# Layer-0 conditioning projection moved to unsplit fp32 column-tiled matmuls, with new weight buffering and a re-timed start-up schedule

A Trainium2 kernel in Tile, reviewed for correctness before it was run.

## The reference

~~~python
import jax, jax.numpy as jnp
from jax import lax
import numpy as np
D_MODEL = 2048
BATCH = 1
SEQ = 256
DEPTH = 2
GRID_W = 64
CTX_LEN = 256
N_BRANCH = 4
BRANCH_W = 512
HEAD_DIM = 64
NA_HEADS = BRANCH_W // HEAD_DIM
NA_WIN_ROWS = 8
NA_WIN_COLS = 16
POOL_SIZES = (2, 4, 8, 16)
POOL_GROUP = BRANCH_W // len(POOL_SIZES)
GQA_Q_HEADS = BRANCH_W // HEAD_DIM
GQA_KV_HEADS = 2
Q_BLOCK = 128
ROPE_THETA = 10000.0
CONV_WIDTH = 31
EPS = 1e-6
PROJ_PARTS = (
    ("a_k", BRANCH_W), ("a_v", BRANCH_W),
    ("c_k", GQA_KV_HEADS * HEAD_DIM), ("c_v", GQA_KV_HEADS * HEAD_DIM),
    ("a_q", BRANCH_W), ("c_q", BRANCH_W),
    ("a_gate", BRANCH_W), ("b_in", BRANCH_W), ("b_gate", BRANCH_W),
    ("c_gate", BRANCH_W), ("d_glu", 2 * BRANCH_W), ("d_gate", BRANCH_W),
    ("merge", N_BRANCH * D_MODEL),
)
KV_COLS = 2 * BRANCH_W + 2 * GQA_KV_HEADS * HEAD_DIM
IN_COLS = sum(w for _, w in PROJ_PARTS)
kernel_name = "hybrid_parallel_gated_diffusion_block"
def split_proj(p):
    out = {}
    off = 0
    for name, w in PROJ_PARTS:
        if off + w > p.shape[-1]:
            break
        out[name] = p[..., off:off + w]
        off += w
    return out
def rms_norm(x, g):
    xf = x.astype(jnp.float32)
    y = xf * lax.rsqrt(jnp.mean(xf * xf, axis=-1, keepdims=True) + EPS)
    return (y * g).astype(x.dtype)
def layer_norm(x, g, b):
    xf = x.astype(jnp.float32)
    mu = jnp.mean(xf, axis=-1, keepdims=True)
    var = jnp.mean(jnp.square(xf - mu), axis=-1, keepdims=True)
    return ((xf - mu) * lax.rsqrt(var + EPS) * g + b).astype(x.dtype)
def modulate(x, g, shift, scale):
    return rms_norm(x, g) * (1 + scale) + shift
def _rope_axis(x, pos):
    half = x.shape[-1] // 2
    freqs = ROPE_THETA ** (-jnp.arange(half, dtype=jnp.float32) / half)
    ang = pos.astype(jnp.float32)[:, None] * freqs[None, :]
    cos = jnp.cos(ang)[:, None, :]
    sin = jnp.sin(ang)[:, None, :]
    xf = x.astype(jnp.float32)
    x1, x2 = xf[..., :half], xf[..., half:]
    return jnp.concatenate([x1 * cos - x2 * sin, x2 * cos + x1 * sin], axis=-1).astype(x.dtype)
def rope_2d(x, rows, cols):
    a = x.shape[-1] // 2
    return jnp.concatenate([_rope_axis(x[..., :a], rows), _rope_axis(x[..., a:], cols)], axis=-1)
def neighbourhood_attention(q, k, v, k_ctx, v_ctx, rpb):
    B, S, H, hd = q.shape
    R = S // GRID_W
    wr = min(NA_WIN_ROWS, R)
    r = jnp.arange(R)
    row_start = jnp.clip(r - wr // 2, 0, R - wr)
    band_rows = row_start[:, None] + jnp.arange(wr)[None, :]
    cq = jnp.arange(GRID_W)
    col_start = jnp.clip(cq - NA_WIN_COLS // 2, 0, GRID_W - NA_WIN_COLS)
    kc = jnp.arange(GRID_W)
    col_ok = (kc[None, :] >= col_start[:, None]) & (kc[None, :] < col_start[:, None] + NA_WIN_COLS)
    row_off = band_rows - r[:, None] + (NA_WIN_ROWS - 1)
    col_off = jnp.clip(kc[None, :] - cq[:, None], -(NA_WIN_COLS - 1), NA_WIN_COLS - 1) + (NA_WIN_COLS - 1)
    bias = rpb[:, row_off[:, None, :, None], col_off[None, :, None, :]].astype(jnp.float32)
    bias = jnp.where(col_ok[None, None, :, None, :], bias, -jnp.inf)
    scale = hd ** -0.5
    qg = q.reshape(B, R, GRID_W, H, hd)
    kg = k.reshape(B, R, GRID_W, H, hd)[:, band_rows]
    vg = v.reshape(B, R, GRID_W, H, hd)[:, band_rows]
    s_band = jnp.einsum('brqhd,brjkhd->bhrqjk', qg, kg).astype(jnp.float32) * scale + bias[None]
    s_ctx = jnp.einsum('brqhd,bchd->bhrqc', qg, k_ctx).astype(jnp.float32) * scale
    nb = wr * GRID_W
    s = jnp.concatenate([s_band.reshape(B, H, R, GRID_W, nb), s_ctx], axis=-1)
    p = jax.nn.softmax(s, axis=-1).astype(v.dtype)
    p_band = p[..., :nb].reshape(B, H, R, GRID_W, wr, GRID_W)
    p_ctx = p[..., nb:]
    o = jnp.einsum('bhrqjk,brjkhd->brqhd', p_band, vg) + jnp.einsum('bhrqc,bchd->brqhd', p_ctx, v_ctx)
    return o.reshape(B, S, H, hd)
def dense_attention(q, k, v):
    B, L, Hq, hd = q.shape
    Hk = k.shape[2]
    qg = q.reshape(B, L, Hk, Hq // Hk, hd)
    s = jnp.einsum('bqkgd,bnkd->bkgqn', qg, k).astype(jnp.float32) * (hd ** -0.5)
    p = jax.nn.softmax(s, axis=-1).astype(v.dtype)
    return jnp.einsum('bkgqn,bnkd->bqkgd', p, v).reshape(B, L, Hq, hd)
def gqa_latent_attention(q, k, v, k_ctx, v_ctx):
    B, S, Hq, hd = q.shape
    k_all = jnp.concatenate([k, k_ctx], axis=1)
    v_all = jnp.concatenate([v, v_ctx], axis=1)
    nblk = S // Q_BLOCK
    qb = jnp.moveaxis(q.reshape(B, nblk, Q_BLOCK, Hq, hd), 1, 0)
    o = lax.map(lambda qi: dense_attention(qi, k_all, v_all), qb)
    return jnp.moveaxis(o, 0, 1).reshape(B, S, Hq, hd)
def multiscale_pool(u, w_pool, pool_scale):
    B, L, W = u.shape
    uf = u.astype(jnp.float32)
    csum = jnp.concatenate([jnp.zeros((B, 1, W), jnp.float32), jnp.cumsum(uf, axis=1)], axis=1)
    t = jnp.arange(L)
    outs = []
    for gi, ksz in enumerate(POOL_SIZES):
        sl = slice(gi * POOL_GROUP, (gi + 1) * POOL_GROUP)
        lo = jnp.clip(t - ksz // 2, 0, L - 1)
        hi = jnp.clip(t + ksz - 1 - ksz // 2, 0, L - 1)
        cg = csum[..., sl]
        mean = (cg[:, hi + 1] - cg[:, lo]) / (hi - lo + 1).astype(jnp.float32)[None, :, None]
        d = (mean - uf[..., sl]).astype(u.dtype)
        outs.append(d @ w_pool[gi])
    return jnp.concatenate(outs, axis=-1) * pool_scale
def conformer_conv(glu_in, conv_w, conv_b, ln_g, ln_b, w_pw):
    a, g = jnp.split(glu_in, 2, axis=-1)
    u = a * jax.nn.sigmoid(g)
    y = lax.conv_general_dilated(
        u, conv_w[:, None, :].astype(u.dtype), window_strides=(1,),
        padding=((CONV_WIDTH // 2, CONV_WIDTH // 2),),
        dimension_numbers=('NWC', 'WIO', 'NWC'), feature_group_count=BRANCH_W) + conv_b
    y = jax.nn.silu(layer_norm(y, ln_g, ln_b))
    return y @ w_pw
def branch_merge(p, o_a, o_b, o_c, o_d, w_branch, w_out):
    outs = (o_a * jax.nn.silu(p['a_gate']), o_b * jax.nn.silu(p['b_gate']),
            o_c * jax.nn.silu(p['c_gate']), o_d * jax.nn.silu(p['d_gate']))
    gates = jax.nn.sigmoid(p['merge'])
    y = 0
    for bi in range(N_BRANCH):
        y = y + gates[..., bi * D_MODEL:(bi + 1) * D_MODEL] * (outs[bi] @ w_branch[bi])
    return y @ w_out
def setup_inputs(seed: int = 0) -> dict:
    key = jax.random.key(seed)
    ks = jax.random.split(key, 24)
    f = jnp.float32
    nrm = lambda k, shape, s: jax.random.normal(k, shape, f) * s
    return {
        "x": nrm(ks[0], (BATCH, SEQ, D_MODEL), 1.0),
        "c": nrm(ks[1], (BATCH, D_MODEL), 1.0),
        "ctx": nrm(ks[2], (BATCH, CTX_LEN, D_MODEL), 1.0),
        "c_ctx": nrm(ks[3], (D_MODEL,), 1.0),
        "w_ada": nrm(ks[4], (DEPTH, D_MODEL, 3 * D_MODEL), D_MODEL ** -0.5),
        "b_ada": nrm(ks[5], (DEPTH, 3 * D_MODEL), 0.01),
        "g_pre": 1.0 + nrm(ks[6], (DEPTH, D_MODEL), 0.05),
        "g_post": 1.0 + nrm(ks[7], (DEPTH, D_MODEL), 0.05),
        "w_in": nrm(ks[8], (DEPTH, D_MODEL, IN_COLS), D_MODEL ** -0.5),
        "na_rpb": nrm(ks[9], (DEPTH, NA_HEADS, 2 * NA_WIN_ROWS - 1, 2 * NA_WIN_COLS - 1), 0.1),
        "pool_w": nrm(ks[10], (DEPTH, len(POOL_SIZES), POOL_GROUP, POOL_GROUP), POOL_GROUP ** -0.5),
        "pool_scale": 1.0 + nrm(ks[11], (DEPTH, BRANCH_W), 0.1),
        "q_norm": 1.0 + nrm(ks[12], (DEPTH, HEAD_DIM), 0.05),
        "k_norm": 1.0 + nrm(ks[13], (DEPTH, HEAD_DIM), 0.05),
        "conv_w": nrm(ks[14], (DEPTH, CONV_WIDTH, BRANCH_W), CONV_WIDTH ** -0.5),
        "conv_b": nrm(ks[15], (DEPTH, BRANCH_W), 0.01),
        "conv_ln_g": 1.0 + nrm(ks[16], (DEPTH, BRANCH_W), 0.05),
        "conv_ln_b": nrm(ks[17], (DEPTH, BRANCH_W), 0.01),
        "conv_pw": nrm(ks[18], (DEPTH, BRANCH_W, BRANCH_W), BRANCH_W ** -0.5),
        "w_branch": nrm(ks[19], (DEPTH, N_BRANCH, BRANCH_W, D_MODEL), BRANCH_W ** -0.5),
        "w_out": nrm(ks[20], (DEPTH, D_MODEL, D_MODEL), D_MODEL ** -0.5),
    }
def reference(x, c, ctx, c_ctx, w_ada, b_ada, g_pre, g_post, w_in, na_rpb, pool_w, pool_scale,
              q_norm, k_norm, conv_w, conv_b, conv_ln_g, conv_ln_b, conv_pw, w_branch, w_out):
    B, S, _ = x.shape
    Cn = ctx.shape[1]
    t = jnp.arange(S)
    rows = t // GRID_W
    cols = t % GRID_W
    hd = HEAD_DIM
    for l in range(DEPTH):
        last = l == DEPTH - 1
        shift, scale, gate = jnp.split(jax.nn.silu(c) @ w_ada[l] + b_ada[l], 3, axis=-1)
        shift_c, scale_c, gate_c = jnp.split(jax.nn.silu(c_ctx) @ w_ada[l] + b_ada[l], 3, axis=-1)
        h = modulate(x, g_pre[l], shift[:, None], scale[:, None])
        hc = modulate(ctx, g_pre[l], shift_c, scale_c)
        p = split_proj(h @ w_in[l])
        pc = split_proj(hc @ (w_in[l, :, :KV_COLS] if last else w_in[l]))
        ka_c = pc['a_k'].reshape(B, Cn, NA_HEADS, hd)
        va_c = pc['a_v'].reshape(B, Cn, NA_HEADS, hd)
        kc_c = rms_norm(pc['c_k'].reshape(B, Cn, GQA_KV_HEADS, hd), k_norm[l])
        vc_c = pc['c_v'].reshape(B, Cn, GQA_KV_HEADS, hd)
        o_a = neighbourhood_attention(p['a_q'].reshape(B, S, NA_HEADS, hd), p['a_k'].reshape(B, S, NA_HEADS, hd),
                                      p['a_v'].reshape(B, S, NA_HEADS, hd), ka_c, va_c, na_rpb[l])
        o_b = multiscale_pool(p['b_in'], pool_w[l], pool_scale[l])
        qc = rope_2d(rms_norm(p['c_q'].reshape(B, S, GQA_Q_HEADS, hd), q_norm[l]), rows, cols)
        kc = rope_2d(rms_norm(p['c_k'].reshape(B, S, GQA_KV_HEADS, hd), k_norm[l]), rows, cols)
        vc = p['c_v'].reshape(B, S, GQA_KV_HEADS, hd)
        o_c = gqa_latent_attention(qc, kc, vc, kc_c, vc_c)
        o_d = conformer_conv(p['d_glu'], conv_w[l], conv_b[l], conv_ln_g[l], conv_ln_b[l], conv_pw[l])
        y = branch_merge(p, o_a.reshape(B, S, BRANCH_W), o_b, o_c.reshape(B, S, BRANCH_W), o_d,
                         w_branch[l], w_out[l])
        x_next = x + gate[:, None] * rms_norm(y, g_post[l])
        if not last:
            o_a_c = dense_attention(pc['a_q'].reshape(B, Cn, NA_HEADS, hd), ka_c, va_c)
            o_b_c = multiscale_pool(pc['b_in'], pool_w[l], pool_scale[l])
            qc_c = rms_norm(pc['c_q'].reshape(B, Cn, GQA_Q_HEADS, hd), q_norm[l])
            o_c_c = dense_attention(qc_c, kc_c, vc_c)
            o_d_c = conformer_conv(pc['d_glu'], conv_w[l], conv_b[l], conv_ln_g[l], conv_ln_b[l], conv_pw[l])
            y_c = branch_merge(pc, o_a_c.reshape(B, Cn, BRANCH_W), o_b_c, o_c_c.reshape(B, Cn, BRANCH_W),
                               o_d_c, w_branch[l], w_out[l])
            ctx = ctx + gate_c * rms_norm(y_c, g_post[l])
        x = x_next
    return x
_drawn_inputs = setup_inputs
def setup_inputs(seed=0):
    import zlib
    import numpy as np
    out = dict(_drawn_inputs(seed))
    spreads = {}
    factors = {'b_ada': 3.121,
     'na_rpb': 8.0,
     'q_norm': 8.0,
     'k_norm': 8.0,
     'conv_b': 8.0,
     'conv_ln_g': 2.957,
     'conv_ln_b': 8.0}
    for name, (base, spread) in spreads.items():
        noise = np.random.default_rng([zlib.crc32(name.encode()), seed]).standard_normal(out[name].shape)
        drawn = base * np.exp(spread * noise) if base else spread * noise
        out[name] = __import__('jax').numpy.asarray(drawn.astype(out[name].dtype))
    for name, factor in factors.items():
        out[name] = (out[name] * factor).astype(out[name].dtype)
    return out
~~~

## The kernel before

This version passed the check below.

Parts that the change does not touch are left out, as marked.

~~~python
from contextlib import ExitStack
from collections import deque
import numpy as np
import concourse.bass as bass
import concourse.tile as tile
from concourse import mybir
from concourse._compat import with_exitstack
F32 = mybir.dt.float32
F32R = mybir.dt.float32r
AF = mybir.ActivationFunctionType
ALU = mybir.AluOpType
AX = mybir.AxisListType
D = 2048
NK = 16
EPS = 1e-6
TAPS = 31
POOLS = (2, 4, 8, 16)
PARTS = (("a_k", 512), ("a_v", 512), ("c_k", 128), ("c_v", 128), ("a_q", 512), ("c_q", 512),
         ("a_gate", 512), ("b_in", 512), ("b_gate", 512), ("c_gate", 512), ("d_glu", 1024),
         ("d_gate", 512), ("merge", 8192))
OFF = {}
_o = 0
# ... lines 23 to 25 left out
KO = ([("b_in", i) for i in range(4)] + [("a_k", i) for i in range(3)],
      [("b_in", i) for i in range(4)] + [("b_gate", i) for i in range(4)])
GLU = [("d_glu", i + 4 * s) for i in range(4) for s in range(2)]
# ... lines 29 to 33 left out
PROJ = ([("a_k", 3)] + _seq("a_q", "a_v", "b_gate", "c_k", "c_v", "c_q", "a_gate", "c_gate",
                                       "d_glu"),
        _seq("d_glu", "a_q", "c_q", "a_k", "a_v", "c_k", "c_v", "a_gate", "c_gate"))
LATE = _seq("d_gate")
ADA_AT = ("a_gate", "c_gate", "d_glu")
CONV_AT = ((2, 2), (0, 12))
MORDER = ((1, 0, 2, 3), (1, 3, 0, 2))
BR = "abcd"
CST = {}
# ... lines 43 to 47 left out
NCST = _o
class Step:
    __slots__ = ("unit", "half", "mm", "post", "pre", "pulls", "again", "cap")
    def __init__(self, unit, half, mm, post=None, pre=None, pulls=("", ""), again=False, cap=1.9):
        self.unit, self.half, self.mm, self.post, self.pre = unit, half, mm, post, pre
        self.pulls, self.again, self.cap = pulls, again, cap
class Unit:
    def __init__(self, src, widths, raw="raw", split="w", keep=False):
        self.src, self.widths, self.keep = src, widths, keep
        self.rpool, self.spool = raw, split
        self.raw = None
        self.hi = {}
        self.lo = {}
class Kernel:
    NU = 73
    NRAW = 3
    NHI, NLO, LOOK = 4, 3, 3
    SLOW = 12
    KEPT = 14
    EARLY = (6, 14)
    def __init__(self, ctx, tc, a, out):
        self.tc, self.nc, self.a, self.out = tc, tc.nc, a, out
        nc = tc.nc
        self.V, self.S, self.T, self.G = nc.vector, nc.scalar, nc.tensor, nc.gpsimd
        pool = lambda n, b, **k: ctx.enter_context(tc.tile_pool(name=n, bufs=b, **k))
        self.cp = pool("const", 1)
        self.rp = pool("raw", self.NRAW)
        self.hp = pool("whi", self.NHI)
        self.lp = pool("wlo", self.NLO)
        self.up = pool("u", self.NU)
# ... lines 78 to 80 left out
        self.prog = []
        self.units = []
        self.side = deque()
        self.back = deque()
# ... lines 85 to 89 left out
    def u(self, p="u", dt=F32):
        return self.up.tile([128, 512], dt, name=self.nm(p), tag="u")
    def us(self, n, T, p="u", dt=F32):
        if T == 512:
            return [self.u(p, dt)[:, :] for _ in range(n)]
        r = []
        while len(r) < n:
            t = self.u(p, dt)
            r += [t[:, 0:256], t[:, 256:512]]
        return r[:n]
    def ps(self, p="p"):
        return self.pp.tile([128, 512], F32, name=self.nm(p), tag="b")
    def sm(self, n):
        return self.sp.tile([128, 64], F32, name=self.nm("sm"), tag="sm")[:, 0:n]
    def const(self, name, w, dt=F32):
        return self.cp.tile([128, w], dt, name=name)
    def defer(self, fn):
        self.dq.append(fn)
    def flush(self):
        q, self.dq = self.dq, []
        for fn in q:
            fn()
    def spend(self, w):
        c = w * 0.00105 + 0.2
        self.spent += c
        if self.spent + c > self.cap:
            self.spent = 0
            return True
        return False
    def split(self, hi, lo, src, lag=False):
        self.S.copy(hi, src)
        sub = lambda: self.V.tensor_tensor(lo, src, hi.bitcast(F32), ALU.subtract)
        self.defer(sub) if lag else sub()
    def mm3(self, out, wh, wl, xh, xl, first, last):
        mm = self.T.matmul
        mm(out, wh, xh, start=first, stop=False)
        mm(out, wh, xl, start=False, stop=False)
        mm(out, wl, xh, start=False, stop=last)
    def cst(self, l, name, i=0, n=1):
        o, _ = CST[name]
        return self.cs[:, l * NCST + o + i:l * NCST + o + i + n]
    def rstd(self, src, n, inv):
        V = self.V
        v, s, r, t = (self.sm(n) for _ in range(4))
        V.tensor_scalar(v, src, inv, EPS, ALU.mult, ALU.add)
        self.S.activation(s, v, AF.Sqrt)
# ... lines 136 to 141 left out
    def tok_sums(self, acc, T, out):
        accs = acc if isinstance(acc, list) else [acc]
        for j in range(T // 128):
            for i, a in enumerate(accs):
                self.T.matmul(out[:, 2 * j:2 * j + 2], a[:, j * 128:(j + 1) * 128], self.ones[:, 0:2],
                              start=i == 0, stop=i == len(accs) - 1)
    def tok_bcast(self, r, T, out, step=2):
        for j in range(T // 128):
            self.T.matmul(out[:, j * 128:(j + 1) * 128], r[:, step * j:step * j + 1].to_broadcast([128, 128]),
                          self.ident, is_transpose=True)
    def add(self, unit, half, mm, **k):
        if unit not in self.units[-2:]:
            self.units.append(unit)
        self.prog.append(Step(unit, half, mm, **k))
    def later(self, d, fn):
        self.later_q.append([self.j + d, fn])
    def pull(self, q):
        i = 0
        while i < len(q):
            try:
                light = next(q[i])
# ... lines 163 to 168 left out
        return i > 0
    def need(self, fn, what):
        n = 0
        if not fn():
            self.flush()
        while not fn():
            assert self.pull(self.side) or self.pull(self.back), what
            self.flush()
            n += 1
        if n:
            self.log.append((self.j, what, n))
    def raw_dma(self, i):
        x = self.units[i]
        n = sum(x.widths)
        x.raw = self.u("raw") if x.rpool == "u" else self.rp.tile([128, 2048], F32, name=self.nm("raw"), tag="raw")
        self.nc.sync.dma_start(x.raw[:, 0:n], x.src)
    def run(self):
        self.log = []
        prog = self.prog
        left = {id(x): len(x.widths) for x in self.units}
        nd, nh, nl, busy = 3, 0, 0, 3
        post = []
        def dmas():
            nonlocal nd, busy
            while nd < len(self.units) and (self.units[nd].rpool == "u" or busy < self.NRAW):
                busy += self.units[nd].rpool != "u"
                self.raw_dma(nd)
                nd += 1
        def ahead(i, n):
            if i >= len(prog) or i > self.j + (self.LOOK if self.j > self.SLOW else 1) or prog[i].unit.raw is None:
                return False
            if prog[i].again or prog[i].unit.spool == "u":
                return True
            return len({(id(p.unit), p.half) for p in prog[self.j:i + 1] if p.unit.spool == "w"}) <= n
        def piece(i, pool, n, dt_op):
            x, h = prog[i].unit, prog[i].half
            w, o = x.widths[h], sum(x.widths[:h])
            if x.spool == "w":
                t = [pool.tile([128, 1024], F32R, name=self.nm(n), tag=n)[:, 0:w]]
            else:
                t = [self.u(n, F32R)[:, 0:512] for _ in range(w // 512)]
            w //= len(t)
            for k, d in enumerate(t):
                dt_op(d, x.raw[:, o + k * w:o + (k + 1) * w], k)
            return t
        def hi_op(i):
            x, h = prog[i].unit, prog[i].half
            if prog[i].again:
                return
            x.hi[h] = piece(i, self.hp, "wh", lambda d, r, k: self.S.copy(d, r))
        def lo_op(i):
            nonlocal busy
            x, h = prog[i].unit, prog[i].half
            if prog[i].again:
                return
            x.lo[h] = piece(i, self.lp, "wl", lambda d, r, k: self.V.tensor_tensor(
                d, r, x.hi[h][k].bitcast(F32), ALU.subtract))
            left[id(x)] -= 1
            if not left[id(x)]:
                busy -= x.rpool != "u"
                dmas()
        self.setup()
        for self.j, st in enumerate(prog):
            self.flush()
            while ahead(nl, self.NLO) or nl <= self.j:
                while nh <= nl or (nh == nl + 1 and ahead(nh, self.NHI)):
                    hi_op(nh)
                    nh += 1
                lo_op(nl)
                nl += 1
            for fn in post:
                fn()
            post = []
            due = [f for f in self.later_q if f[0] <= self.j]
            self.later_q = [f for f in self.later_q if f[0] > self.j]
            for _, fn in due:
                fn()
            if st.pre:
                st.pre()
            hi, lo = st.unit.hi[st.half], st.unit.lo[st.half]
            if st.again or not st.unit.keep:
                del st.unit.hi[st.half], st.unit.lo[st.half]
            if st.unit.spool == "w":
                hi, lo = hi[0], lo[0]
            self.cap = st.cap
            for part in range(2):
                if part:
                    self.flush()
                for c in st.pulls[part]:
                    self.pull(self.side if c == "s" else self.back)
                st.mm(hi, lo, part)
            if st.post:
                post.append(st.post)
        self.flush()
        for fn in post:
            fn()
        self.flush()
        return self.log
    def setup(self):
        nc, a, V, S = self.nc, self.a, self.V, self.S
        self.cs = self.const("cs", 2 * NCST)
        self.ct = self.const("ct", 32)
        self.ident = self.const("ident", 128)
        self.onesr = self.const("onesr", 128, F32R)
        self.ones = self.const("ones", 128)
        self.perm = self.const("perm", 128)
        self.hsum = self.const("hsum", 50, F32R)
        self.row1 = self.const("row1", 32, F32R)
        self.sx = self.const("sx", 8)
        self.zs = self.const("zs", 8)
        self.ab = [self.const(f"ab{l}", 64) for l in range(2)]
        self.gg = [self.const(f"gg{l}", 32) for l in range(2)]
        self.sc = self.const("sc", 32)
        self.sc4 = self.const("sc4", 64, F32R)
        self.hlf = self.const("hlf", 2 * (4 * TAPS + 8))
        nc.sync.dma_start(self.ct, a["cT"])
        self.x = []
        for k in range(NK):
            t = self.u("x")
            nc.sync.dma_start(t, a["xT"][k])
            self.x.append(t)
        for i, n in enumerate(("ident", "cst", "perm")):
            nc.sync.dma_start(self.cs if n == "cst" else getattr(self, n), a[n])
            self.raw_dma(i)
        hsum = self.u("heads")
        nc.sync.dma_start(hsum[:, 0:96], a["hsum"])
        V.memset(self.ones, 1.0)
        th = self.sm(32)
        S.activation(th, self.ct, AF.Tanh, scale=0.5)
        V.scalar_tensor_tensor(self.sc, th, 1.0, self.ct, ALU.add, ALU.mult)
        V.tensor_scalar(self.sc, self.sc, 0.5, None, ALU.mult)
        s4 = self.sc4.rearrange("p (n h) -> p n h", h=2)
        V.tensor_copy(s4[:, :, 0], self.sc)
        V.tensor_tensor(s4[:, :, 1], self.sc, s4[:, :, 0].bitcast(F32), ALU.subtract)
        sq = None
        for k in range(NK):
            t = self.u("sq")
            S.activation(t, self.x[k], AF.Square)
            if k:
                V.tensor_tensor(sq, sq, t, ALU.add)
            else:
                sq = t
        st = {}
        def sums():
            p = st["p"] = self.ps()
            self.tok_sums(sq, 512, p)
        def rstd():
            V.tensor_copy(self.sx, st["p"][:, 0:8])
            st["r"] = self.rstd(self.sx, 8, 1.0 / D)
        def bcast():
            p = st["p"] = self.ps()
            self.tok_bcast(st["r"], 512, p)
        def copy():
            self.R = self.u("R")
            S.copy(self.R, st.pop("p"))
        self.j = 0
        for i, fn in zip((0, 2, 4, 5), (sums, rstd, bcast, copy)):
            self.later(i, fn)
        V.tensor_copy(self.onesr, self.ones)
        self.later(4, lambda: self.setup_consts(hsum))
    def setup_consts(self, hsum):
        V = self.V
        V.tensor_copy(self.hsum, hsum[:, 0:50])
        V.tensor_copy(self.row1, hsum[:, 64:96])
        for l in range(2):
            V.tensor_scalar(self.cst(l, "b_scale", 0, 16), self.cst(l, "b_scale", 0, 16), 1.0, None, ALU.add)
            V.tensor_scalar(self.hlf[:, l * 132:l * 132 + 124], self.cst(l, "conv_w", 0, 124), 0.5, None, ALU.mult)
            V.tensor_scalar(self.hlf[:, l * 132 + 124:l * 132 + 132], self.cst(l, "ln_g", 0, 8), 0.5, None, ALU.mult)
    def mod_cols(self, l, k, scale, shift):
        ab = self.ab[l].rearrange("p (k c s) -> p k c s", c=2, s=2)
        self.V.tensor_scalar(ab[:, k, 0, :], scale, self.cst(l, "b_scale", k), self.cst(l, "g_pre", k),
                             ALU.add, ALU.mult)
        self.V.tensor_scalar(ab[:, k, 1, :], shift, self.cst(l, "b_shift", k), None, ALU.add)
    def modulate(self, l, k, s, out, xn):
        ab = self.ab[l].rearrange("p (k c s) -> p k c s", c=2, s=2)
        self.S.activation(out, xn, AF.Identity, scale=ab[:, k, 0, s:s + 1], bias=ab[:, k, 1, s:s + 1])
    def startup(self):
        V, S, T = self.V, self.S, self.T
        self.hh, self.hl = [None] * NK, [None] * NK
        def build(k):
            xn = self.x[k]
            for s in range(2):
                self.modulate(0, k, s, xn[:, s * 256:(s + 1) * 256], xn[:, s * 256:(s + 1) * 256])
            hi, lo = self.u("hh", F32R), self.u("hl", F32R)
            self.split(hi, lo, xn, lag=True)
            self.hh[k], self.hl[k] = [hi[:, :]], [lo[:, :]]
            self.x[k] = None
        pa = {}
        def ada(g, q, half):
            def mm(hi, lo, i):
                if q == 0 and half == 0 and i == 0:
                    pa[g] = self.ps("pa")
                rb = 4 * q + 2 * half + i
                w = self.sc4[:, 4 * rb:4 * rb + 4]
                T.matmul(pa[g][0:4, :], w, hi[i], start=rb == 0, stop=False)
                T.matmul(pa[g][0:4, :], w, lo[i], start=False, stop=rb == 15)
            return mm
        def ada_post(g):
            def post():
                row = self.u("row")
                S.copy(row[0:4, :], pa.pop(g)[0:4, :])
                def cols():
                    pc = self.ps()
                    for j in range(4):
                        T.matmul(pc[:, 4 * j:4 * j + 4], row[0:4, j * 128:(j + 1) * 128], self.ident[0:4, 0:4],
                                 is_transpose=True)
                    for i in range(2):
                        V.tensor_tensor(self.x[2 * g + i], self.x[2 * g + i], self.R, ALU.mult)
                    def mods():
                        t = self.sm(16)
                        V.tensor_copy(t, pc[:, 0:16])
                        t4 = t.rearrange("p (j s h) -> p j s h", s=2, h=2)
                        V.tensor_tensor(t4[:, :, :, 0], t4[:, :, :, 0], t4[:, :, :, 1], ALU.add)
                        for i in range(2):
                            self.mod_cols(0, 2 * g + i, t4[:, 2 * i, :, 0], t4[:, 2 * i + 1, :, 0])
                    self.defer(mods)
                self.later(1, cols)
                for i in range(2):
                    self.later(2 + i, lambda i=i: build(2 * g + i))
            return post
        pk = {}
        def kout(k, h):
            def mm(hi, lo, part):
                for c in (((0, 1), (2, 3)), ((4, 5), (6,)))[h][part]:
                    if k == 0:
                        pk[c] = self.ps("pk")
                    s = slice((c - 4 * h) * 128, (c - 4 * h + 1) * 128)
                    self.mm3(pk[c], hi[:, s], lo[:, s], self.hh[k][0], self.hl[k][0], k == 0, k == 15)
            return mm
        def kpost():
            for c, (n, i) in enumerate(KO[0]):
                self.store(0, n, i, pk[c])
            self.side.append(self.pool_task(0))
        def add_ada(g, q):
            x = Unit(self.a["ada0"][4 * g + q], [1024, 1024], split="u")
            for half in range(2):
                last = q == 3 and half == 1
                self.add(x, half, ada(g, q, half), post=ada_post(g) if last else None)
        def add_k():
            for k in range(NK):
                for h in range(2):
                    x = Unit(self.a[f"wk0{h}"][k], [512 - 128 * h], raw="u")
                    self.add(x, 0, kout(k, h), post=kpost if k == 15 and h else None)
                    yield
        ks = add_k()
        for g in range(8):
            for q in range(4):
                add_ada(g, q)
                for _ in range((0, 1, 0, 3)[q] if g else 0):
                    next(ks)
        for _ in ks:
            pass
    def store(self, l, n, i, p):
        V, S = self.V, self.S
        L = self.L
        T = L["T"] if n not in ("a_k", "a_v", "c_k", "c_v") else 512
        p = p[:, 0:T]
        if n.endswith("_gate"):
            b = n[0]
            t = self.slot(b + "g", i, T)
            S.activation(t, p, AF.Tanh, scale=0.5)
# ... lines 430 to 443 left out
        else:
            t = self.slot(n, i, T)
            S.copy(t, p)
            L[n, i] = t
    def slot(self, key, i, T, dt=F32):
        L = self.L
# ... lines 450 to 455 left out
    def try_gate(self, b, i):
        L = self.L
# ... lines 458 to 465 left out
    def proj_mm(self, box, xh, xl, T, half, nk=8):
        def mm(hi, lo, part):
            if half == 0 and part == 0:
                box.append(self.ps("pm"))
            XH, XL = xh(), xl()
            for i in range(part * nk // 2, (part + 1) * nk // 2):
                k = half * nk + i
                s = slice(i * 128, (i + 1) * 128)
                o = 0
                n = len(XH[k])
                for e, (ph, pl) in enumerate(zip(XH[k], XL[k])):
                    w = ph.shape[-1]
                    wh, wl = (hi[:, s], lo[:, s]) if not isinstance(hi, list) else (
# ... lines 479 to 481 left out
                    o += w
        return mm
    def pool_task(self, l):
        L, V, S, T = self.L, self.V, self.S, self.T
        W = L["T"]
        ns = W // 256
        pw = self.u("pw")
        self.nc.sync.dma_start(pw, self.a["poolw"][l])
        inv = [self.u("inv") for _ in range(2)]
        for i in range(2):
            self.nc.sync.dma_start(inv[i], self.a["invc"][i])
        ph, pl = self.u("pwh", F32R), self.u("pwl", F32R)
        yield
        self.split(ph, pl, pw, lag=True)
        fins = []
        def tick():
# ... lines 498 to 500 left out
        def finish(g, acc):
            d = {}
            def parts():
                d["h"], d["l"] = self.us(1, W, "dh", F32R)[0], self.us(1, W, "dl", F32R)[0]
                self.split(d["h"], d["l"], acc, lag=True)
            def mm():
                d["p"] = self.ps()[:, 0:W]
                s = slice(g * 128, (g + 1) * 128)
                self.mm3(d["p"], ph[:, s], pl[:, s], d["h"], d["l"], True, True)
            def evac():
                o = self.slot("ob", g, W)
                S.activation(o, d.pop("p"), AF.Copy, scale=self.cst(l, "pool_scale", g))
                self.defer(lambda: self.out_ready("b", g, o))
            return deque([lambda: None, parts, lambda: None, lambda: None, mm, evac])
        self.spent = 0
        for g, ksz in enumerate(POOLS):
            src = L.pop(("b_in", g))
            acc = self.us(1, W, "pacc")[0]
# ... lines 519 to 533 left out
            else:
                V.tensor_tensor(acc, acc, iv, ALU.mult)
            V.tensor_tensor(acc, acc, src, ALU.subtract)
            fins.append(finish(g, acc))
            tick()
            yield
        while any(fins):
            tick()
            yield
    def conv_task(self, l):
        L, V, S, T = self.L, self.V, self.S, self.T
        W = L["T"]
# ... lines 546 to 549 left out
        self.hold = True
        while self.busy:
            self.pull(self.back)
            yield
# ... lines 554 to 577 left out
        th, tl = self.us(1, W, "ch", F32R)[0], self.us(1, W, "cl", F32R)[0]
        self.split(th, tl, t, lag=True)
        yield
        yield
        p = self.ps()[:, 0:W]
        T.matmul(p, self.onesr, th, start=True, stop=False)
        T.matmul(p, self.onesr, tl, start=False, stop=True)
        yield
        for i in range(4):
# ... lines 587 to 598 left out
        yield
        r = self.rstd(p[:, 0:W // 64], W // 64, 1.0 / 512)
        yield
        yield
# ... lines 603 to 607 left out
        for i in range(7):
# ... lines 609 to 615 left out
            if 0 <= i - 3 < 4:
                self.split(sh[i - 3], sl[i - 3], accs[i - 3], lag=True)
                accs[i - 3] = None
            if 0 <= i - 1 < 4:
# ... lines 620 to 623 left out
        L["conv"] = sh, sl
        self.hold = False
    def conv_pw(self, l):
        x = Unit(self.a["convpw"][l], [1024, 1024])
        def mm(half):
            def f(hi, lo, part):
                L = self.L
                W = L["T"]
                c = 2 * half + part
                if c == 0:
                    self.need(lambda: "conv" in L, "conv")
                sh, sl = L["conv"]
                p = L["cp", c] = self.ps()[:, 0:W]
                for k in range(4):
                    s = slice((part * 4 + k) * 128, (part * 4 + k + 1) * 128)
                    self.mm3(p, hi[:, s], lo[:, s], sh[k], sl[k], k == 0, k == 3)
            return f
        def post(half):
            def f():
                L = self.L
# ... lines 644 to 650 left out
        for half in range(2):
            self.add(x, half, mm(half), post=post(half))
    def attn(self, units):
        n = len(units)
        at = lambda i: units[i] if 0 <= i < n else None
        units[0]["prep"][0]()
        yield
        units[0]["prep"][1]()
        yield
        for i in range(n + 3):
# ... lines 661 to 723 left out
    def att_soft(self, x):
        V, S = self.V, self.S
# ... lines 726 to 728 left out
        P = x["P"] = self.us(2, 512 if x["lat"] else 256, "P")
# ... lines 730 to 763 left out
    def att_out(self, x):
# ... lines 765 to 767 left out
        L = self.L
# ... lines 769 to 785 left out
    def units_a(self, l):
        L = self.L
        W = L["T"]
# ... lines 789 to 813 left out
    def attn_c(self, l):
        L, V, S, T = self.L, self.V, self.S, self.T
        W = L["T"]
# ... lines 817 to 826 left out
        def square(i):
# ... lines 828 to 830 left out
            self.split(*sq[i], t, lag=True)
        def sums(i):
            for e, t in enumerate(sq.pop(i)):
                T.matmul(ss[0:10, 0:wd[i]], self.hsum[:, 10 * i:10 * i + 10], t, start=i == 0 and e == 0,
# ... lines 835 to 905 left out
    def ada_task(self, kind):
        V, T = self.V, self.T
# ... lines 908 to 918 left out
        def finish(g, accs):
            parts = []
            def hi():
                for a in accs:
                    parts.append((self.u("ah", F32R), self.u("al", F32R)))
                    self.split(*parts[-1], a, lag=True)
            def sums():
                nonlocal rows
                if rows is None:
# ... lines 928 to 987 left out
    def layer_proj(self, l, parts):
        rate = self.rate
        for n, i in parts:
# ... lines 991 to 997 left out
            T = 512 if kv or l == 0 else 256
# ... lines 999 to 1002 left out
            def pre():
                self.need(lambda: self.ctx_ready, "ctx 1")
            def post(n=n, i=i, box=box):
                self.store(l, n, i, box.pop())
                if (n, i) == (("c_q", 3) if l == 0 else ("c_v", 0)):
# ... lines 1008 to 1016 left out
    def values(self, l, g):
        x = Unit(self.a["wv"][4 * l + g], [1024, 1024])
        def mm(half):
            def f(hi, lo, part):
                L = self.L
# ... lines 1022 to 1031 left out
        def post():
            L = self.L
# ... lines 1034 to 1043 left out
    def layer_merge(self, l):
        T = 512 if l == 0 else 256
        V, S = self.V, self.S
# ... lines 1047 to 1049 left out
        for bi, b in enumerate(MORDER[l]):
# ... lines 1051 to 1053 left out
            def begin(b=b, o=o):
                L = self.L
# ... lines 1056 to 1064 left out
            def branch(f0, o=o, bp=bp):
                def mm(hi, lo, c):
                    p = self.ps("pb")[:, 0:T]
                    for k in range(4):
# ... lines 1069 to 1101 left out
    def tok_mm(self, box, xs, k0):
        def mm(hi, lo, part):
            k = k0 + part
            if k == 0:
# ... lines 1106 to 1112 left out
    def merge_tok(self):
        V, S = self.V, self.S
# ... lines 1115 to 1117 left out
        for bi, b in enumerate(MORDER[1]):
# ... lines 1119 to 1121 left out
            def begin(b=b, o=o):
                L = self.L
# ... lines 1124 to 1131 left out
            def branch(half, q, o=o):
                def mm(hi, lo, part):
                    k = 2 * half + part
                    if k == 0:
# ... lines 1136 to 1189 left out
    def out_tok(self):
        V, S = self.V, self.S
# ... lines 1192 to 1215 left out
    def tail_tok(self):
        V = self.V
# ... lines 1218 to 1226 left out
    def x1_task(self):
# ... lines 1228 to 1240 left out
        self.x1t = r
    def gate_rows(self, row):
        self.ggb = []
        for F in range(4):
# ... lines 1245 to 1253 left out
    def ysplit(self, l, k):
        T = 512 if l == 0 else 256
# ... lines 1256 to 1258 left out
    def layer_out(self, l):
        T = 512 if l == 0 else 256
        S = self.S
# ... lines 1262 to 1333 left out
    def sum_up(self, key, o, t):
        n = t.shape[-1]
        if key in self.sums:
            a = self.sums[key][:, o:o + n]
            self.defer(lambda: self.V.tensor_tensor(a, a, t, ALU.add))
        else:
            self.sums[key] = t
    def tail0(self):
        V, S = self.V, self.S
        self.new_layer(1)
        zg, sums, G = self.zg[0], self.sums, NK // 2
        self.x1 = [None] * G
        self.hh, self.hl = [[] for _ in range(NK)], [[] for _ in range(NK)]
# ... lines 1347 to 1357 left out
        def build(s, g):
# ... lines 1359 to 1362 left out
            hi, lo = self.u("hh", F32R), self.u("hl", F32R)
            self.split(hi, lo, t, lag=True)
            for i in range(2):
                self.hh[2 * g + i].append(hi[:, i * 256:i * 256 + 256])
                self.hl[2 * g + i].append(lo[:, i * 256:i * 256 + 256])
        def lat_task():
            self.need(lambda: "ss1" in self.ada_done, "ada 1")
            for g in range(3):
                self.load_x(g, 0)
            yield
            yield
            p = self.ps()
            self.tok_sums(sums["zz"], 256, p)
            self.tok_sums(sums["xz"], 512, p[:, 4:12])
            r = self.rstd(p[:, 0:4], 4, 1.0 / D)
            t = self.sm(4)
            V.tensor_tensor(t, r, p[:, 8:12], ALU.mult)
            V.scalar_tensor_tensor(t, p[:, 4:8], 2.0, t, ALU.mult, ALU.add)
            V.tensor_tensor(t, t, r, ALU.mult)
            V.tensor_tensor(t, t, self.sx[:, 0:4], ALU.add)
            r2 = self.rstd(t, 4, 1.0 / D)
            yield
            yield
# ... lines 1386 to 1403 left out
        def ctx_task():
            for g in range(2):
                self.load_x(g, 1)
            p = self.ps()
            self.tok_sums(sums["zz"][:, 256:512], 256, p)
            yield
            r = self.rstd(p[:, 0:4], 4, 1.0 / D)
            yield
            yield
            R = self.u("R")[:, 0:256]
            p = self.ps()
            self.tok_bcast(r, 256, p)
            S.copy(R, p[:, 0:256])
            yield
            xs, sq = [], []
# ... lines 1419 to 1432 left out
            yield
            t = self.sm(4)
            S.copy(t, p[:, 4:8])
            V.tensor_tensor(t, t, p[:, 0:4], ALU.add)
            r = self.rstd(t, 4, 1.0 / D)
            yield
            yield
# ... lines 1440 to 1442 left out
            yield
            S.copy(R2, p[:, 0:256])
            yield
            for g in range(G + 1):
# ... lines 1447 to 1452 left out
            self.ctx_ready = True
        self.ctx_ready = self.lat_ready = False
        self.side.append(lat_task())
        self.ctx_task = ctx_task
    def start1(self):
        pk = {}
        def kout(k):
            def mm(hi, lo, part):
                for c in range(4 * part, 4 * part + 4):
                    if k == 0 and c % 2 == 0:
                        pk[c // 2] = self.ps("pk")
                    s = slice(c * 128, (c + 1) * 128)
                    o = pk[c // 2][:, (c % 2) * 256:(c % 2) * 256 + 256]
                    self.mm3(o, hi[:, s], lo[:, s], self.hh[k][0], self.hl[k][0], k == 0 and c % 2 == 0,
                             k == 15 and c % 2 == 1)
            return mm
        def post():
            for c, (n, i) in enumerate(KO[1]):
                self.store(1, n, i, pk[c // 2][:, (c % 2) * 256:(c % 2) * 256 + 256])
            self.side.append(self.pool_task(1))
# ... lines 1473 to 1479 left out
        for g in range(8):
            x = Unit(self.a["wk1"][g], [1024, 1024])
            for half in range(2):
                k = 2 * g + half
                self.add(x, half, kout(k), pre=lambda k=k: pre(k), post=post if k == 15 else None, pulls=("", ""))
    def new_layer(self, l):
        self.L = dict(T=512 if l == 0 else 256, gate={}, outr={}, done=set())
    def build(self):
# ... lines 1488 to 1491 left out
        self.wi = self.bi = self.ti = 0
        self.x1_done, self.x1t = False, None
        self.ada_done = set()
        self.hold = self.busy = False
        self.y, self.zg = {}, {}
        self.new_layer(0)
# ... lines 1498 to 1522 left out
def layout(inp):
# ... lines 1524 to 1530 left out
    for l in range(2):
        sh, sc, ga = np.split(inp["b_ada"][l], 3)
        cw = inp["conv_w"][l].reshape(TAPS, 4, 128).transpose(2, 1, 0).reshape(128, 4 * TAPS)
        cst += [_cols(sc), _cols(sh), _cols(ga), _cols(inp["g_pre"][l]), _cols(inp["g_post"][l]),
                _cols(inp["pool_scale"][l]), cw, _cols(inp["conv_b"][l]), _cols(inp["conv_ln_g"][l]),
                _cols(inp["conv_ln_b"][l]), np.tile(inp["q_norm"][l], 2)[:, None],
                np.tile(inp["k_norm"][l], 2)[:, None]]
# ... lines 1538 to 1542 left out
    gate = lambda g: [2 * D + 512 * g + 128 * i for i in range(4)]
    a["ada0"] = np.concatenate([ada_cols(0, pair(g)).reshape(4, 4, 128, 512).transpose(0, 2, 1, 3).reshape(4, 128, 2048)
                                for g in range(8)])
    a["adaD"] = np.stack([ada_cols(0, gate(g)) for g in range(4)] + [ada_cols(1, pair(g)) for g in range(8)]
# ... lines 1547 to 1553 left out
    for l in range(2):
        wm.append(_tiles(w_in[l], [col(n, i) for n, i in PROJ[l] if n != "a_v"]))
        for bi, b in enumerate(MORDER[l]):
            if b == 3:
                wm.append(_tiles(w_in[l], [col(n, i) for n, i in LATE]))
# ... lines 1559 to 1567 left out
    a["wt"], a["wbt"], a["wot"] = np.concatenate(wt), np.concatenate(wbt), _moved(w_out[1])
    rows = np.concatenate([np.split(inp["b_ada"][1], 3)[2], inp["g_post"][1]]).reshape(8, 1, 512)
    a["gpar"] = np.broadcast_to(rows, (8, 128, 512))
    a["wm"] = np.concatenate(wm)
# ... lines 1572 to 1579 left out
    qc, kc = q % 64, k % 64
    st = np.clip(qc - 8, 0, 48)
    ok = (kc >= st) & (kc < st + 16)
    co = np.clip(kc - qc, -15, 15) + 15
    b = np.where(ok[None, None], inp["na_rpb"][:, :, ro, co], f32(-1e30))
    a["bias"] = b.reshape(2, 8, 2, 128, 256).transpose(0, 1, 3, 2, 4).reshape(2, 8, 128, 512)
    a["ident"] = np.eye(128, dtype=f32)
    perm = np.zeros((128, 128), f32)
    for m in range(128):
        if m % 32 < 16:
            perm[m + 16, m] = -1.0
        else:
            perm[m - 16, m] = 1.0
    a["perm"] = perm
    hsum = np.zeros((128, 5, 10), f32)
    for i in range(5):
        for h in range(2):
            hsum[64 * h:64 * h + 64, i, h + (2 * i - 2 if i else 8)] = 1.0
    a["hsum"] = np.zeros((128, 96), f32)
    a["hsum"][:, 0:50] = hsum.reshape(128, 50)
    a["hsum"][:, 64 + 15] = 1.0
    hexp = np.zeros((10, 768), f32)
    hexp[:, 0:640] = hsum.transpose(2, 1, 0).reshape(10, 640)
    a["hexp"] = hexp.reshape(10, 2, 384).transpose(1, 0, 2)
    t = np.arange(256)
    freqs = f32(10000.0) ** (-np.arange(16, dtype=f32) / f32(16))
    d = np.arange(128) % 64
    pos = np.where((d < 32)[:, None], (t // 64)[None, :], (t % 64)[None, :]).astype(f32)
    ang = pos * freqs[d % 16][:, None]
    a["rope"] = np.concatenate([np.cos(ang), np.sin(ang)], 1).astype(f32)
    inv = []
    for ksz in POOLS:
        lo = np.clip(t - ksz // 2, 0, 255)
        hi = np.clip(t + ksz - 1 - ksz // 2, 0, 255)
        inv.append(np.tile((f32(1) / (hi - lo + 1).astype(f32))[None, :], (128, 1)))
    a["invc"] = np.stack([np.concatenate(inv[0:2], 1), np.concatenate(inv[2:4], 1)])
    return {n: np.ascontiguousarray(v) for n, v in a.items()}
def kernel(**inputs):
    import concourse.bacc as bacc
    from concourse.bass_utils import run_bass_kernel_spmd
    arrays = layout({n: np.asarray(v) for n, v in inputs.items()})
    nc = bacc.Bacc("TRN2", target_bir_lowering=False, num_devices=1)
    args, feed = {}, {}
    for n, v in arrays.items():
        feed[f"in_{n}_dram"] = v
        args[n] = nc.dram_tensor(f"in_{n}_dram", v.shape, mybir.dt.from_np(v.dtype), kind="ExternalInput").ap()
    out = nc.dram_tensor("out_0_dram", (256, D), F32, kind="ExternalOutput").ap()
# ... lines 1627 to 1631 left out
~~~

## The change

The layer-0 conditioning product drops its hi/lo weight split and multiplies raw fp32 weights straight from four [128, 512] "u" tiles. Four row blocks go to the four 32-column strips of the array through a zero-padded stationary tile `scz`, and a small matmul with `sel` folds the four strips into per-channel columns. Each weight unit is now one step instead of two, with up to `NF` units loaded ahead. The set-up and the interleaved first projection steps are moved up to match the shorter schedule.

~~~diff
--- before.py
+++ after.py
@@ -61,9 +61,10 @@
 class Kernel:
     NU = 73
     NRAW = 3
     NHI, NLO, LOOK = 4, 3, 3
-    SLOW = 12
+    NF = 6
+    SLOW = 6
     KEPT = 14
     EARLY = (6, 14)
     def __init__(self, ctx, tc, a, out):
         self.tc, self.nc, self.a, self.out = tc, tc.nc, a, out
@@ -179,20 +180,29 @@
             self.log.append((self.j, what, n))
     def raw_dma(self, i):
         x = self.units[i]
         n = sum(x.widths)
+        if x.rpool == "f":
+            x.raw = [self.u("aw") for _ in range(4)]
+            for k, t in enumerate(x.raw):
+                self.nc.sync.dma_start(t, x.src[:, k * 512:k * 512 + 512])
+            return
         x.raw = self.u("raw") if x.rpool == "u" else self.rp.tile([128, 2048], F32, name=self.nm("raw"), tag="raw")
         self.nc.sync.dma_start(x.raw[:, 0:n], x.src)
     def run(self):
         self.log = []
         prog = self.prog
         left = {id(x): len(x.widths) for x in self.units}
-        nd, nh, nl, busy = 3, 0, 0, 3
+        nd, nh, nl, busy, full = 4, 0, 0, 0, 4
         post = []
         def dmas():
-            nonlocal nd, busy
-            while nd < len(self.units) and (self.units[nd].rpool == "u" or busy < self.NRAW):
-                busy += self.units[nd].rpool != "u"
+            nonlocal nd, busy, full
+            while nd < len(self.units):
+                p = self.units[nd].rpool
+                if p == "raw" and busy == self.NRAW or p == "f" and full == self.NF:
+                    break
+                busy += p == "raw"
+                full += p == "f"
                 self.raw_dma(nd)
                 nd += 1
         def ahead(i, n):
             if i >= len(prog) or i > self.j + (self.LOOK if self.j > self.SLOW else 1) or prog[i].unit.raw is None:
@@ -214,21 +224,28 @@
         def hi_op(i):
             x, h = prog[i].unit, prog[i].half
             if prog[i].again:
                 return
+            if x.rpool == "f":
+                x.hi[h] = x.raw
+                return
             x.hi[h] = piece(i, self.hp, "wh", lambda d, r, k: self.S.copy(d, r))
         def lo_op(i):
             nonlocal busy
             x, h = prog[i].unit, prog[i].half
             if prog[i].again:
                 return
+            if x.rpool == "f":
+                x.lo[h] = None
+                return
             x.lo[h] = piece(i, self.lp, "wl", lambda d, r, k: self.V.tensor_tensor(
                 d, r, x.hi[h][k].bitcast(F32), ALU.subtract))
             left[id(x)] -= 1
             if not left[id(x)]:
-                busy -= x.rpool != "u"
+                busy -= x.rpool == "raw"
                 dmas()
         self.setup()
+        dmas()
         for self.j, st in enumerate(prog):
             self.flush()
             while ahead(nl, self.NLO) or nl <= self.j:
                 while nh <= nl or (nh == nl + 1 and ahead(nh, self.NHI)):
@@ -256,8 +273,11 @@
                     self.flush()
                 for c in st.pulls[part]:
                     self.pull(self.side if c == "s" else self.back)
                 st.mm(hi, lo, part)
+            if st.unit.rpool == "f":
+                full -= 1
+                dmas()
             if st.post:
                 post.append(st.post)
         self.flush()
         for fn in post:
@@ -278,9 +298,9 @@
         self.zs = self.const("zs", 8)
         self.ab = [self.const(f"ab{l}", 64) for l in range(2)]
         self.gg = [self.const(f"gg{l}", 32) for l in range(2)]
         self.sc = self.const("sc", 32)
-        self.sc4 = self.const("sc4", 64, F32R)
+        self.sel = self.const("sel", 2)
         self.hlf = self.const("hlf", 2 * (4 * TAPS + 8))
         nc.sync.dma_start(self.ct, a["cT"])
         self.x = []
         for k in range(NK):
@@ -291,16 +311,17 @@
             nc.sync.dma_start(self.cs if n == "cst" else getattr(self, n), a[n])
             self.raw_dma(i)
         hsum = self.u("heads")
         nc.sync.dma_start(hsum[:, 0:96], a["hsum"])
+        self.raw_dma(3)
         V.memset(self.ones, 1.0)
         th = self.sm(32)
         S.activation(th, self.ct, AF.Tanh, scale=0.5)
         V.scalar_tensor_tensor(self.sc, th, 1.0, self.ct, ALU.add, ALU.mult)
         V.tensor_scalar(self.sc, self.sc, 0.5, None, ALU.mult)
-        s4 = self.sc4.rearrange("p (n h) -> p n h", h=2)
-        V.tensor_copy(s4[:, :, 0], self.sc)
-        V.tensor_tensor(s4[:, :, 1], self.sc, s4[:, :, 0].bitcast(F32), ALU.subtract)
+        self.scz = self.u("scz")
+        V.memset(self.scz, 0.0)
+        V.tensor_copy(self.scz.rearrange("p (n c) -> p n c", c=32)[:, :, 0:2], self.sc.rearrange("p (n c) -> p n c", c=2))
         sq = None
         for k in range(NK):
             t = self.u("sq")
             S.activation(t, self.x[k], AF.Square)
@@ -321,16 +342,17 @@
         def copy():
             self.R = self.u("R")
             S.copy(self.R, st.pop("p"))
         self.j = 0
-        for i, fn in zip((0, 2, 4, 5), (sums, rstd, bcast, copy)):
+        for i, fn in zip((0, 1, 2, 3), (sums, rstd, bcast, copy)):
             self.later(i, fn)
         V.tensor_copy(self.onesr, self.ones)
-        self.later(4, lambda: self.setup_consts(hsum))
+        self.later(2, lambda: self.setup_consts(hsum))
     def setup_consts(self, hsum):
         V = self.V
         V.tensor_copy(self.hsum, hsum[:, 0:50])
         V.tensor_copy(self.row1, hsum[:, 64:96])
+        V.tensor_copy(self.sel, hsum[:, 50:52])
         for l in range(2):
             V.tensor_scalar(self.cst(l, "b_scale", 0, 16), self.cst(l, "b_scale", 0, 16), 1.0, None, ALU.add)
             V.tensor_scalar(self.hlf[:, l * 132:l * 132 + 124], self.cst(l, "conv_w", 0, 124), 0.5, None, ALU.mult)
             V.tensor_scalar(self.hlf[:, l * 132 + 124:l * 132 + 132], self.cst(l, "ln_g", 0, 8), 0.5, None, ALU.mult)
@@ -353,35 +375,32 @@
             self.split(hi, lo, xn, lag=True)
             self.hh[k], self.hl[k] = [hi[:, :]], [lo[:, :]]
             self.x[k] = None
         pa = {}
-        def ada(g, q, half):
-            def mm(hi, lo, i):
-                if q == 0 and half == 0 and i == 0:
+        def ada(g, q):
+            def mm(hi, lo, part):
+                if part:
+                    return
+                if q == 0:
                     pa[g] = self.ps("pa")
-                rb = 4 * q + 2 * half + i
-                w = self.sc4[:, 4 * rb:4 * rb + 4]
-                T.matmul(pa[g][0:4, :], w, hi[i], start=rb == 0, stop=False)
-                T.matmul(pa[g][0:4, :], w, lo[i], start=False, stop=rb == 15)
+                for i in range(4):
+                    rb = 4 * q + i
+                    T.matmul(pa[g][32 * i:32 * i + 32, :], self.scz[:, 32 * rb:32 * rb + 32], hi[i], start=q == 0,
+                             stop=q == 3)
             return mm
         def ada_post(g):
             def post():
                 row = self.u("row")
-                S.copy(row[0:4, :], pa.pop(g)[0:4, :])
+                S.copy(row, pa.pop(g))
                 def cols():
                     pc = self.ps()
                     for j in range(4):
-                        T.matmul(pc[:, 4 * j:4 * j + 4], row[0:4, j * 128:(j + 1) * 128], self.ident[0:4, 0:4],
-                                 is_transpose=True)
+                        T.matmul(pc[:, 2 * j:2 * j + 2], row[:, j * 128:(j + 1) * 128], self.sel, start=True, stop=True)
                     for i in range(2):
                         V.tensor_tensor(self.x[2 * g + i], self.x[2 * g + i], self.R, ALU.mult)
                     def mods():
-                        t = self.sm(16)
-                        V.tensor_copy(t, pc[:, 0:16])
-                        t4 = t.rearrange("p (j s h) -> p j s h", s=2, h=2)
-                        V.tensor_tensor(t4[:, :, :, 0], t4[:, :, :, 0], t4[:, :, :, 1], ALU.add)
                         for i in range(2):
-                            self.mod_cols(0, 2 * g + i, t4[:, 2 * i, :, 0], t4[:, 2 * i + 1, :, 0])
+                            self.mod_cols(0, 2 * g + i, pc[:, 4 * i:4 * i + 2], pc[:, 4 * i + 2:4 * i + 4])
                     self.defer(mods)
                 self.later(1, cols)
                 for i in range(2):
                     self.later(2 + i, lambda i=i: build(2 * g + i))
@@ -399,12 +418,10 @@
             for c, (n, i) in enumerate(KO[0]):
                 self.store(0, n, i, pk[c])
             self.side.append(self.pool_task(0))
         def add_ada(g, q):
-            x = Unit(self.a["ada0"][4 * g + q], [1024, 1024], split="u")
-            for half in range(2):
-                last = q == 3 and half == 1
-                self.add(x, half, ada(g, q, half), post=ada_post(g) if last else None)
+            x = Unit(self.a["ada0"][4 * g + q], [2048], raw="f", split="u")
+            self.add(x, 0, ada(g, q), post=ada_post(g) if q == 3 else None)
         def add_k():
             for k in range(NK):
                 for h in range(2):
                     x = Unit(self.a[f"wk0{h}"][k], [512 - 128 * h], raw="u")
@@ -413,9 +430,9 @@
         ks = add_k()
         for g in range(8):
             for q in range(4):
                 add_ada(g, q)
-                for _ in range((0, 1, 0, 3)[q] if g else 0):
+                for _ in range((0, 1, 1, 2)[q] if g else 0):
                     next(ks)
         for _ in ks:
             pass
     def store(self, l, n, i, p):
@@ -1597,8 +1614,10 @@
             hsum[64 * h:64 * h + 64, i, h + (2 * i - 2 if i else 8)] = 1.0
     a["hsum"] = np.zeros((128, 96), f32)
     a["hsum"][:, 0:50] = hsum.reshape(128, 50)
     a["hsum"][:, 64 + 15] = 1.0
+    for i in range(2):
+        a["hsum"][i::32, 50 + i] = 1.0
     hexp = np.zeros((10, 768), f32)
     hexp[:, 0:640] = hsum.transpose(2, 1, 0).reshape(10, 640)
     a["hexp"] = hexp.reshape(10, 2, 384).transpose(1, 0, 2)
     t = np.arange(256)
~~~

## The check

The check is the build for the chip, then a run in the instruction-level simulator with its race detector on. The run must end, and the outputs must be finite and agree with the reference within bounds. The ways it can end:

A. it passes
B. a data race: two accesses to the same memory (SBUF, PSUM or DRAM) that nothing orders, a PSUM bank conflict among them
C. a semaphore race: a wait that different increments can meet, or an increment or clear that is not ordered with a wait and can change what the wait sees
D. deadlock or hang: instructions wait on each other for ever, whether the build finds the cycle, the simulator stops, or the run times out
E. NaN or inf turns up in an output or on the way
F. wrong values: finite, but they differ from the reference by more than the check allows
G. a read of memory that was never written or still holds another tile's data, or an access out of bounds
H. the build refuses the kernel: no space, an operand or instruction that the hardware rules do not allow, or a check of the builder such as low-precision accumulation
I. the chip stops the program with an error

## The review, before the run

The riskiest area is the start-up schedule. An ada unit used to take two steps and now takes one, while the delays in `ada_post` are unchanged.

**Order inside a step.** `run` does: flush, hi/lo ops, posts, due `later` functions, `pre`, `mm` part 0, flush, `mm` part 1. `build(k)` ends in `self.split(hi, lo, xn, lag=True)`. That emits `S.copy(hi, src)` at once but only queues the subtract that writes `lo`. If `build(k)` falls due in the step that consumes k, part 0 of `kout` is emitted before `lo` has any writer.

**Steps for g=0.**
- ada(0,0..3) are j=0..3, ada(1,0) and ada(1,1) are 4 and 5, and k0h0 is 6.
- `ada_post(0)` runs at j=4, so `cols` is due at 5, `build(0)` at 6 and `build(1)` at 7.
- At j=6 `build(0)` copies `hh[0]` and defers the subtract for `hl[0]`.
- Part 0 of k0h0 then emits `mm3` for chunks 0 and 1, including `mm(out, wh, xl, ...)` on `hl[0]`. The flush comes only before part 1.
- The k steps carry no `pre` and empty `pulls`, so nothing else flushes.

Before the change, post(0) ran at j=8, `build(0)` at 10 and k0h0 at 12, so the subtract was out in time.

**The same at the end.** Let ada(7,3) be step J.
- The post runs at J+1 and `build(14)` at J+3.
- The pattern `(0, 1, 1, 2)` leaves two k steps after q=3, so k14h0 is also J+3. The old `(0, 1, 0, 3)` put it at J+4.
- Middle groups are safe: `build(2)` is at 12 and k2h0 at 14. `build(1)` is at 7 and k1h0 at 10; `build(15)` is at J+4 and k15h0 at J+5.

Tile orders a read after writes already traced. Here the write is traced later, so it can only be ordered after the read. The matmul therefore reads a tile with no data, possibly in a slot left by another "u" tile. An unwritten-read complaint is the natural result. A build refusal or an allocation cycle is possible, because the slot is given at first write.

**Checked and found safe.**
- `scz`: `[:, 32*rb + s]` takes `sc[:, 2*rb + s]`; the other 30 columns are memset to zero. `rb = 4 * q + i` matches the `ada0` layout.
- Strip outputs: four 32-partition strips share one bank, each opened by `start=q == 0`. The Trainium skill's PSUM page says the clear covers the bank by written quadrants, so no strip clears another. Its TensorE page allows output starts 0/32/64/96. Builder acceptance of fp32 at 96 is a small residual risk.
- `sel`: ones at partitions 0, 32, 64, 96 and at 1, 33, 65, 97, in unused `hsum` columns 50:52. It is copied at j=2 and first used at 5.
- `pc` columns: 2j+s, so `4*i` is scale and `4*i+2` is shift, as before. `mod_cols` takes one PSUM tensor input; its scalars are in SBUF.
- R chain: sums, rstd, bcast and copy at 0, 1, 2, 3; R is used at 5.
- PSUM: seven `pk` banks plus one. For g≥1, `pc` is read by `mods` in the second k step, before pa[g+1] opens, so eight banks suffice if the pool has eight.
- Prefetch: `full` starts at 4 for the four DMAs in setup, reaches 6, and falls once per f step. Every unit is loaded before its step.
- "u" slots: near g=7 about 28 hh/hl, 24 weight tiles, about 6 raw k tiles and a few others, under 73.
- Numerics: unsplit fp32 with exact zeros in the padding loses nothing.

Least trusted: `for _ in range((0, 1, 1, 2)[q] if g else 0)` against `self.later(2 + i, lambda i=i: build(2 * g + i))`.

A 0.08, B 0.02, C 0.01, D 0.08, E 0.06, F 0.05, G 0.58, H 0.11, I 0.01

Forecast: G.

## The result

The version read memory that it had not written, or went out of bounds.

~~~text
RuntimeError: Attempt to read data for sbuf tensor hl106_380 (id: 122) accessed memory that's potentially conflicting with
  - heads29_155 (line 92, id: 50)
~~~

## The repair

A later version passed the same check. Against the failing version:

~~~diff
--- before.py
+++ after.py
@@ -425,19 +425,19 @@
             for k in range(NK):
                 for h in range(2):
                     x = Unit(self.a[f"wk0{h}"][k], [512 - 128 * h], raw="u")
                     self.add(x, 0, kout(k, h), post=kpost if k == 15 and h else None)
                     yield
         ks = add_k()
         for g in range(8):
             for q in range(4):
                 add_ada(g, q)
-                for _ in range((0, 1, 1, 2)[q] if g else 0):
+                for _ in range(((0, 0, 0, 0), (0, 0, 1, 3), (0, 1, 1, 2), (0, 1, 0, 3))[min(g, 2) + g // 7][q]):
                     next(ks)
         for _ in ks:
             pass
     def store(self, l, n, i, p):
         V, S = self.V, self.S
         L = self.L
         T = L["T"] if n not in ("a_k", "a_v", "c_k", "c_v") else 512
         p = p[:, 0:T]
         if n.endswith("_gate"):
~~~

## Why

The fault lies in the new step schedule. `kout` for k=0 reads `hl[0]` before any instruction that writes it has been emitted.

**Lines that cause it.** `build` ends in `self.split(hi, lo, xn, lag=True)`. That emits `self.S.copy(hi, src)` at once but passes the subtract that writes `lo` to `defer`. Within a step, `run` emits due `later` functions, then `mm` part 0, then `self.flush()`, then part 1. A `build` that falls due in the step of its own consumer therefore gets its subtract out only after part 0.

The change makes each ada unit one step with `self.add(x, 0, ada(g, q), ...)`. The delays in `ada_post` stay at 1, 2 and 3. The interleave is `(0, 1, 1, 2)[q] if g else 0`.

**Order of events.**
- j=0..3 are ada(0,0) to ada(0,3). j=4 and 5 are ada(1,0) and ada(1,1). j=6 is k0h0.
- `ada_post(0)` runs at j=4, so `build(0)` is due at j=6.
- At j=6 `build(0)` takes names for `hh` and `hl`, emits the copy and queues the subtract.
- Part 0 then emits `mm3` for chunks 0 and 1, whose `mm(out, wh, xl, start=False, stop=False)` reads `hl[0]`.
- The flush before part 1 emits the write too late to order those reads after it.

**The tool's message.** The names agree with this. Sixteen `x` tiles, twelve `aw` tiles and then `heads` make `heads29`. The same count is continued through set-up, the prefetches and the steps to j=6. With four names for `rstd`, `hh` of `build(0)` is 105 and its `hl` is 106, the tile in the message. `heads` is last read in `setup_consts`, due at j=2, so its "u" slot is free for reuse by j=6. The later write evidently gave `hl106` that slot. The matmul read came before the write and met bytes that still belonged to `heads29`.

**A second instance.** With ada(7,3) at j=57, `build(14)` is due at 60 and k14h0 is also step 60. The run stopped before this could show (not run).

**What the repair does.** It changes only the interleave table.
- Row `(0, 0, 1, 3)` for g=1 puts k0h0 at j=7, after ada(1,2) at 6. `build(0)` is still due at 6, and its subtract goes out at the flush between the parts of step 6. `build(1)` is due at 7 and k1h0 is step 10.
- Row `(0, 1, 0, 3)` for g=7 puts ada(7,3) at 56 and `build(14)` at 59, while k14h0 stays at 60. This removes the second instance.
- Row `(0, 1, 1, 2)` for g=2..6 is unchanged and has nothing to do with the fault. `build(2)` is due at 11 and k2h0 is step 14.

The count of k steps is the same, 28 inside the groups and four after. This is a cure: the write now precedes the read in traced order, so Tile can order them. Nothing is silenced. The new matmul form, `sel`, `scz`, `NF` and `SLOW` are untouched by the repair and passed with it.

**Not settled.** The message names the tile but not the reading instruction. `nm` and part of `rstd` are left out, so the count to 106 rests on one name per tile and on no further tiles in `rstd`. No run shows whether repairing only the g=1 row would have failed at k14.

## On a chip

By the code it would do harm on a chip. The matmul would take whatever bytes lie in the slot, such as the 0/1 table of `heads`, as the low part of `h`, multiply them by the high half of the weights and add the product into chunks 0 and 1, which are `b_in` 0 and 1, with nothing in the kernel to notice. How far the output would move was not measured.

## The review in hindsight

The forecast was right, in cause and in letter. The deciding step was to set the unchanged `later` delays against the new step numbers and reach "`build(0)` at 6" beside "k0h0 is 6", then to notice that "The flush comes only before part 1." The remark that the matmul might read a tile in "a slot left by another "u" tile" is what the message reports.

It also found the same coincidence at k14h0 by counting from ada(7,3). That is the place the last row of the repair's table moves. Clearing the middle groups matches the row left unchanged.

The residual doubts, builder acceptance of an fp32 output at partition 96 and the PSUM bank count, did not materialise: the later version passed with both as they were. No real flaw stands out.

## What to carry to other kernels

When a change shortens a schedule, recount every delayed action that is measured in steps, and compare its due step with the first step that consumes its result. Where part of a producer is deferred to a flush, as with the `lo` half here, falling due in the same step as the consumer is already too late for any read emitted before that flush. Check the first and last groups separately, since a steady pattern can be safe in the middle and collide at both ends. Tile's own tracking orders a read after writes that were emitted before it, not after one emitted later.
